# A change to a kernel

A Trainium2 kernel in Tile for eight cores. Each change is traced through the code before it is run; then its result is given, and at the end why.

## The inputs

From the reference program:

~~~python
D_MODEL = 2048
BATCH = 1
SEQ = 256
DEPTH = 1
HEAD_DIM = 128
SB_HEADS = 8
NSA_HEADS = 8
NSA_KV_GROUPS = 2
NSA_HPG = NSA_HEADS // NSA_KV_GROUPS
CMP_BLOCK = 32
CMP_STRIDE = 16
SLC_BLOCK = 64
N_SELECT = 16
WINDOW = 512
Q_BLOCK = 128
SLC_Q_BLOCK = 64
D_FF = 5632
NORM_EPS = 1e-6
NEG_INF = -1e30
FORCED_SCORE = 1e9
IN_SIZES = ([SB_HEADS * HEAD_DIM] * 3 + [NSA_HEADS * HEAD_DIM]
            + [NSA_KV_GROUPS * HEAD_DIM] * 6 + [3 * NSA_HEADS, 2 * D_MODEL])
IN_COLS = sum(IN_SIZES)
kernel_name = "hybrid_stickbreaking_nsa_macaron_block"
_drawn_inputs = setup_float32
def setup_float32(seed: int = 0) -> dict:
    key = jax.random.key(0)
    ks = jax.random.split(key, 22)
    f32 = jnp.float32
    L = DEPTH
    dense = lambda k, shape, fan_in: jax.random.normal(k, shape, f32) * fan_in ** -0.5
    gain = lambda k: 1.0 + 0.02 * jax.random.normal(k, (L, D_MODEL), f32)
    return {
        "x": jax.random.normal(ks[0], (BATCH, SEQ, D_MODEL), f32),
        "ffn1_pre_g": gain(ks[1]),
        "ffn1_w_in": dense(ks[2], (L, D_MODEL, 2 * D_FF), D_MODEL),
        "ffn1_w_out": dense(ks[3], (L, D_FF, D_MODEL), D_FF),
        "ffn1_post_g": gain(ks[4]),
        "mix_pre_g": gain(ks[5]),
        "w_in": dense(ks[6], (L, D_MODEL, IN_COLS), D_MODEL),
        "cmp_pos_k": 0.02 * jax.random.normal(ks[7], (L, CMP_BLOCK, HEAD_DIM), f32),
        "cmp_k_w1": dense(ks[8], (L, CMP_BLOCK * HEAD_DIM, HEAD_DIM), CMP_BLOCK * HEAD_DIM),
        "cmp_k_w2": dense(ks[9], (L, HEAD_DIM, HEAD_DIM), HEAD_DIM),
        "cmp_pos_v": 0.02 * jax.random.normal(ks[10], (L, CMP_BLOCK, HEAD_DIM), f32),
        "cmp_v_w1": dense(ks[11], (L, CMP_BLOCK * HEAD_DIM, HEAD_DIM), CMP_BLOCK * HEAD_DIM),
        "cmp_v_w2": dense(ks[12], (L, HEAD_DIM, HEAD_DIM), HEAD_DIM),
        "w_branch_sb": dense(ks[13], (L, SB_HEADS * HEAD_DIM, D_MODEL), SB_HEADS * HEAD_DIM),
        "w_branch_nsa": dense(ks[14], (L, NSA_HEADS * HEAD_DIM, D_MODEL), NSA_HEADS * HEAD_DIM),
        "w_out": dense(ks[15], (L, D_MODEL, D_MODEL), D_MODEL),
        "mix_post_g": gain(ks[16]),
        "ffn2_pre_g": gain(ks[17]),
        "ffn2_w_in": dense(ks[18], (L, D_MODEL, 2 * D_FF), D_MODEL),
        "ffn2_w_out": dense(ks[19], (L, D_FF, D_MODEL), D_FF),
        "ffn2_post_g": gain(ks[20]),
    }
def setup_float32(seed=0):
    import zlib
    import numpy as np
    out = dict(_drawn_inputs(seed))
    spreads = {}
    factors = {'ffn1_pre_g': 3.527,
     'ffn1_post_g': 5.35,
     'mix_pre_g': 3.046,
     'cmp_pos_k': 28.971,
     'cmp_pos_v': 27.742,
     'mix_post_g': 12.349,
     'ffn2_pre_g': 19.716,
     'ffn2_post_g': 36.948}
    for name, (base, spread) in spreads.items():
        noise = np.random.default_rng([zlib.crc32(name.encode()), seed]).standard_normal(out[name].shape)
        drawn = base * np.exp(spread * noise) if base else spread * noise
        out[name] = __import__('jax').numpy.asarray(drawn.astype(out[name].dtype))
    for name, factor in factors.items():
        out[name] = (out[name] * factor).astype(out[name].dtype)
    return out
def setup_inputs():
    return {k: jnp.asarray(v).astype(jnp.bfloat16) for k, v in setup_float32(0).items()}
~~~

## The kernel

This version passes the check below. Parts that the changes do not touch are left out, as marked.

~~~python
import numpy as np
import ml_dtypes
import concourse.bass as bass
import concourse.tile as tile
from concourse import mybir
bf = mybir.dt.bfloat16
f32 = mybir.dt.float32
A = mybir.AluOpType
AF = mybir.ActivationFunctionType
AX = mybir.AxisListType.X
ET = mybir.EngineType
NB = ml_dtypes.bfloat16
ALL = ("core_a", "core_b", "hbm")
SCALE = 128.0 ** -0.5
NEG = -1e30
EPS = 1e-6
def input_shard_spec():
    c2 = (None, None, ALL)
    c1 = (None, ALL)
    r1 = (None, ALL, None)
    return {
        "ffn2_w_out": c2, "w_branch_sb": c2, "w_branch_nsa": c2, "w_out": c2,
        "ffn1_post_g": c1, "mix_pre_g": c1, "mix_post_g": c1, "ffn2_pre_g": c1, "ffn2_post_g": c1,
        "ffn1_w_out": r1, "cmp_k_w1": r1, "cmp_v_w1": r1, "cmp_pos_k": r1, "cmp_pos_v": r1,
    }
def _common_table():
    i = np.arange(128)
    ident = np.eye(128)
    negtri = -(i[:, None] > i[None, :]).astype(np.float64)
    negones = -np.ones((128, 128))
    past = (i[:, None] < i[None, :]).astype(np.float64)
    negm = np.where(past > 0, 0.0, NEG)
    return np.concatenate([ident, negtri, negones, past, negm], axis=1).astype(NB)
def _sel_table():
    t = np.zeros((128, 4))
    for r in range(8):
        for i, w in enumerate((1.0, 1.0, 2.0, 1.0)):
            t[4 * r + i, i] = w / 2048
    return t.astype(NB)
def _head_table():
# ... lines 41 to 53 left out
    return out.astype(NB)
def kernel(tc, ins, outs):
    nc = tc.nc
    with tc.sbuf_pool(name="sb", bufs=1) as sb, tc.psum_pool(name="ps", bufs=1) as pp:
        with tc.manual_schedule(engines={ET.PE, ET.SP, ET.Activation, ET.DVE, ET.Pool}):
            _body(tc, nc, sb, pp, ins, outs)
def _body(tc, nc, sb, pp, ins, outs):
    x_in = ins["x"][0]
    out = outs[0][0]
    V, S, P = nc.vector, nc.scalar, nc.tensor
# ... lines 64 to 67 left out
    def st(shape, dt=f32, name="t", tag="", bufs=None):
        names[name] = names.get(name, 0) + 1
        return sb.tile(shape, dt, name=f"{name}_{names[name]}", tag=tag, bufs=bufs)
    def ps(tag="mm", dt=f32):
        names["ps"] = names.get("ps", 0) + 1
        n = {"mm": 4, "y": 2, "st": 2}[tag]
        return pp.tile([128, 512 if dt == f32 else 1024], dt, name=f"ps_{names['ps']}", tag="p" + tag, bufs=n)
    begun = set()
    def mm(o, l, r, start, stop):
        first = o.tensor.name not in begun
        begun.add(o.tensor.name)
        P.matmul(o, l, r, start=first, stop=stop, skip_group_check=True)
    class Stream:
        def __init__(self, items):
            self.items = items
        def fill(self, n=None):
            n = len(self.items) if n is None else n
            for it in self.items[:n]:
                it()
            self.items = self.items[n:]
# ... lines 88 to 98 left out
    pw = ps("st")
    for i in range(5):
        mm(pw[:], warm[:, 0:128], warm[:], True, True)
    nc.scalar.dma_start(out=cst[:, 128:640], in_=common[:, 128:640])
    gst2 = st([16, 128], bf, "gst2")
    row = 0
    for nm in ("ffn1_post_g", "mix_pre_g", "mix_post_g", "ffn2_pre_g"):
        nc.scalar.dma_start(out=gst2[row:row + 2, :], in_=ins[nm][0].rearrange("(k p) -> k p", p=128))
        row += 2
    for nm in ("cmp_pos_k", "cmp_pos_v"):
        nc.scalar.dma_start(out=gst2[row:row + 4, :], in_=ins[nm][0])
        row += 4
    pid = nc.sync.partition_id()
    vpid = nc.vector.partition_id()
    ident, negtri, negones = cst[:, 0:128], cst[:, 128:256], cst[:, 256:384]
    past, negm = cst[:, 384:512], cst[:, 512:640]
    eps = st([128, 1], f32, "eps")
    V.memset(eps[:], EPS)
    one = st([128, 1], f32, "one")
    V.memset(one[:], 1.0)
    sel = st([128, 4, 128], f32, "sel")
    selrow = st([128, 4], bf, "selrow")
    nc.scalar.dma_start(out=selrow[:], in_=nc.inline_tensor(_sel_table(), "sel_tab")[:, :])
    ones1f = st([128, 128], f32, "ones1f")
    V.memset(ones1f[:], 1.0)
    h1 = st([128, 16, 256], bf, "h1", tag="h8")
    queue = []
    issued = []
    WINDOW = 4
    def load(dst, src):
        d = nc.sync.dma_start(out=dst, in_=src)
        if len(issued) >= WINDOW:
            tc.add_manual_dep(d.ins, issued[-WINDOW].ins.name,
                              mybir.DependencyInfo(mybir.DependencyClass.Sync, mybir.DependencyReason.DATA),
                              reason="pace")
        issued.append(d)
        return d
    def load_wi(w_in):
        wa = st([128, 16, 2, 256], bf, "wia", tag="wia")
        v = w_in[0].rearrange("(k p) (t c) -> p k t c", p=128, t=2)
        for k in range(0, 16, 4):
            for t in range(2):
                load(wa[:, k:k + 4, t, :], v[:, k:k + 4, t, bass.ds(pid * 704, 256)])
        return wa
    def load_wb(w_in):
        wb = st([128, 16, 960], bf, "wib", tag="wib")
        v = w_in[0].rearrange("(k p) (t c) -> p k t c", p=128, t=2)
        for k in range(0, 16, 2):
            for t in range(2):
                load(wb[:, k:k + 2, t * 512:t * 512 + 448], v[:, k:k + 2, t, bass.ds(pid * 704 + 256, 448)])
        return wb
    def load_wo(w_out):
        wo = st([128, 44, 256], bf, "wo", tag="wo")
        v = w_out[0].rearrange("(r q) c -> q r c", q=704)
        for m in range(5):
            for r in range(0, 8, 4):
                load(wo[:, m * 8 + r:m * 8 + r + 4, :], v[m * 128:(m + 1) * 128, r:r + 4, :])
        v2 = w_out[0].rearrange("(j o q) c -> q j o c", q=704, o=2)
        for o in range(2):
            load(wo[o * 64:(o + 1) * 64, 40:44, :], v2[640:704, :, o, :])
        return wo
    xo = st([128, 2, 256], bf, "xo", tag="kT")
    wa1 = load_wi(ins["ffn1_w_in"])
    nc.sync.dma_start(out=xo[:], in_=x_in.rearrange("(h p) c -> p h c", p=128)[:, :, bass.ds(pid * 256, 256)])
    htab = st([128, 336], bf, "htab")
    nc.sync.dma_start(out=htab[:], in_=heads[bass.ds(pid, 1), :, :].rearrange("o p c -> p (o c)"))
    wb1 = load_wb(ins["ffn1_w_in"])
# ... lines 166 to 174 left out
    mw = ins["w_in"][0].rearrange("(k p) c -> p k c", p=128)
# ... lines 176 to 188 left out
    for i, nm in enumerate(("k", "v")):
        load(cw1[:, i], ins[f"cmp_{nm}_w1"][0].rearrange("(i d) h -> d i h", d=128))
        load(cw2[:, i], ins[f"cmp_{nm}_w2"][0])
    gpost = st([128, 256], bf, "gpost")
    nc.sync.dma_start(out=gpost[:], in_=ins["ffn2_post_g"][0].partition_broadcast(128))
    act = st([128, 48, 256], bf, "act", tag="act")
    xh1 = st([128, 2, 8, 2, 128], bf, "xh1")
    stats = [st([128, 128], f32, f"stats{i}") for i in range(4)]
    cpart = st([128, 8, 60], f32, "cpart")
    fstat = [st([128, 8, 1], f32, f"fstat{i}") for i in range(2)]
    gv = st([128, 40], f32, "gv")
    p0 = ps("st", bf)
    P.transpose(p0[:, 0:16], gst[:], ident[0:16, 0:16])
    V.tensor_copy(gv[:, 0:16], p0[:, 0:16])
    g1, gp1, gn1, gp2, gn2 = gv[:, 0:16], gv[:, 16:18], gv[:, 18:20], gv[:, 20:22], gv[:, 22:24]
    sq4 = st([128, 2, 2], f32, "sq4")
    junk = st([128, 1024], bf, "junk", tag="junk")
    for c in range(2):
        for h in range(2):
            pt = ps("mm", bf)
            for i in range(8):
                f = c * 8 + i
                P.transpose(pt[:, i * 128:(i + 1) * 128], xt[:, h, f * 128:(f + 1) * 128], ident)
            V.tensor_tensor(h1[:, c * 8:(c + 1) * 8, h * 128:(h + 1) * 128], pt[:].rearrange("p (a b) -> p a b", a=8),
                            g1[:, c * 8:(c + 1) * 8].unsqueeze(2).to_broadcast([128, 8, 128]), op=A.mult)
            S.activation(junk[:], xt[:, h, c * 1024:(c + 1) * 1024], AF.Square, accum_out=sq4[:, c, h:h + 1])
    ssum = st([128, 2], f32, "ssum")
    V.tensor_tensor(ssum[:], sq4[:, 0], sq4[:, 1], op=A.add)
    rst = st([128, 2], f32, "rst")
    S.activation(rst[:], ssum[:], AF.Ln, bias=eps[:], scale=1.0 / 2048)
    S.activation(rst[:], rst[:], AF.Exp, scale=-0.5)
    diag = st([128, 2, 128], f32, "diag", tag="xg", bufs=2)
    for h in range(2):
        V.tensor_scalar(diag[:, h], ident, rst[:, h:h + 1], None, op0=A.mult)
    R1 = st([128, 256], f32, "R1", tag="xgp", bufs=2)
    for t in stats:
        V.memset(t[:], 0.0)
    with tc.collective(replica_groups=[list(range(8))],
                       shared_outs=[act[:], xh1[:], cpart[:], *[s[:] for s in stats], *[f[:] for f in fstat]],
                       sems=60) as cc:
        nsem = [0]
        def send(dst, src, pat="R p f -> S p R f"):
            sem = cc.sems[nsem[0]]
            nsem[0] += 1
            inc = cc.remote_dma_broadcast_einops(dst, src, remote_sem=sem, repeat=pat)
            cc.wait_inc(sem, inc, acquire=[dst])
        def scatter(dst, src):
            sem = cc.sems[nsem[0]]
            nsem[0] += 1
            inc = cc.remote_dma_broadcast_einops(dst, src, remote_sem=sem, rearrange="R p S f -> S p R f")
            cc.wait_inc(sem, inc, acquire=[dst])
        def silu_mul(pg, pu, R, o, shape):
            t1 = st(shape, f32, "t1", tag="t1", bufs=2)
            V.tensor_tensor(t1[:], pg, R, op=A.mult)
            tcl = st(shape, f32, "tcl", tag="tcl", bufs=2)
            V.tensor_scalar(tcl[:], t1[:], -40.0, None, op0=A.max)
            S.activation(tcl[:], tcl[:], AF.Exp, scale=-1.0)
            S.activation(tcl[:], tcl[:], AF.Ln, bias=one[:shape[0]])
            S.activation(tcl[:], tcl[:], AF.Exp, scale=-1.0)
            t2 = st(shape, f32, "t2", tag="t2", bufs=2)
            V.tensor_tensor(t2[:], pu, R, op=A.mult)
            V.tensor_tensor(t1[:], t1[:], t2[:], op=A.mult)
            last = lambda: V.tensor_tensor(o, t1[:], tcl[:], op=A.mult)
            return last
        def unit_w(wa, wb, m, k):
            if m < 2:
                return [wa[:, k, t, m * 128:(m + 1) * 128] for t in range(2)]
            if m < 5:
                return [wb[:, k, t * 512 + (m - 2) * 128:t * 512 + (m - 1) * 128] for t in range(2)]
            return [wb[:, k, 384:512]]
        def join_rest(wb, k=0, n=16):
            V.tensor_copy(wb[:, k:k + n, 448:512], wb[:, k:k + n, 896:960])
        def unit_mm(pu, wa, wb, m, rhs, T, ks):
            for k in ks:
                for t, w in enumerate(unit_w(wa, wb, m, k)):
                    mm(pu[:, t * T:(t + 1) * T], w, rhs(k), k == 0, k == 15)
        def silu_own(pu, m):
            if m < 5:
                silu_mul(pu[:, 0:256], pu[:, 256:512], R1[:], act[:, 40 + m], [128, 256])()
            else:
                silu_mul(pu[0:64, 0:256], pu[64:128, 0:256], R1[0:64], act[0:64, 45], [64, 256])()
        pending = []
        def flush():
            while pending:
                pending.pop(0)()
        def unit_out(pu, m, R, T, off):
            if m < 5:
                a = st([128, T], bf, "au", tag="au", bufs=3)
                last = silu_mul(pu[:, 0:T], pu[:, T:2 * T], R, a[:], [128, T])
                dst = act[:, m * 8:(m + 1) * 8, off:off + T]
            else:
                a = st([64, T], bf, "ar", tag="ar", bufs=2)
                last = silu_mul(pu[0:64, 0:T], pu[64:128, 0:T], R[0:64], a[:], [64, T])
                dst = act[0:64, 40:48, off:off + T]
            flush()
            def done():
                last()
                send(dst, a[:])
            pending.append(done)
        def stack_rem(off, T):
            v = act[:, 40:48, off:off + T].rearrange("p (j o) t -> p o j t", o=2)
            V.tensor_copy(v[64:128, 0], v[0:64, 1])
        def wrow(kk):
            return kk if kk < 40 else 40 + (kk - 40) // 2
        def unit_ks(m):
            return range(m * 8, m * 8 + 8) if m < 5 else range(40, 48, 2)
        V.memset(act[64:128, 45], 0.0)
        rhs1 = lambda k: h1[:, k, :]
        pu = [ps("y"), ps("y")]
        for k0 in range(0, 16, 4):
            for m in range(2):
                unit_mm(pu[m], wa1, wb1, m, rhs1, 256, range(k0, k0 + 4))
            if k0 == 8:
                pR = ps("st")
                for h in range(2):
                    mm(pR[:, h * 128:(h + 1) * 128], ones1f[:], diag[:, h], True, True)
                S.copy(R1[:], pR[:, 0:256])
        for m in range(2):
            silu_own(pu[m], m)
        pu = {m: ps("mm") for m in (5, 2, 3, 4)}
        for k0 in range(0, 8, 2):
            for m in (2, 3, 4):
                unit_mm(pu[m], wa1, wb1, m, rhs1, 256, (k0, k0 + 1))
        join_rest(wb1)
        for m in (2, 5, 3, 4):
            unit_mm(pu[m], wa1, wb1, m, rhs1, 256, range(0 if m == 5 else 8, 16))
            silu_own(pu[m], m)
        wm = st([128, 16, 2, 256], bf, "wm", tag="wia")
        for b in range(2):
            for k in range(0, 16, 4):
                load(wm[:, k:k + 4, b, :], mw[:, k:k + 4, bass.ds(pid * 256 + 5656 + b * 2048, 256)])
        wbr = st([128, 2, 8, 256], bf, "wbr", tag="x8")
        for b, nm in enumerate(("w_branch_sb", "w_branch_nsa")):
            for k in range(0, 8, 4):
                load(wbr[:, b, k:k + 4], ins[nm][0].rearrange("(k p) c -> p k c", p=128)[:, k:k + 4])
        wov = st([128, 16, 256], bf, "wov", tag="h8")
        for k in range(0, 16, 4):
            load(wov[:, k:k + 4], ins["w_out"][0].rearrange("(k p) c -> p k c", p=128)[:, k:k + 4])
        p0 = ps("st", bf)
        P.transpose(p0[:, 0:16], gst2[:], ident[0:16, 0:16])
        V.tensor_copy(gv[:, 16:32], p0[:, 0:16])
        V.tensor_scalar(gv[:, 16:18], gv[:, 16:18], 0.5, None, op0=A.mult)
        V.tensor_copy(sel[:], selrow[:].unsqueeze(2).to_broadcast([128, 4, 128]))
        po = ps("st", bf)
        for h in range(2):
            for c in range(2):
                P.transpose(po[:, (c * 2 + h) * 128:(c * 2 + h + 1) * 128], xo[:, h, c * 128:(c + 1) * 128], ident)
        xown = st([128, 2, 256], f32, "xown", tag="xres", bufs=2)
        V.tensor_copy(xown[:].rearrange("p a b -> p (a b)"), po[:, 0:512])
        def bc2(ap):
            return ap.unsqueeze(1).to_broadcast([128, 2, 128])
# ... lines 340 to 344 left out
        class Bd:
            def __init__(self, h, sidx, gp, gn, xprev, xdst, xh):
# ... lines 347 to 350 left out
                self.xg = st([128, 2, 128], f32, "xg", tag="xg", bufs=2)
                self.xgp = st([128, 2, 128], f32, "xgp", tag="xgp", bufs=2)
                self.xsq = st([128, 2, 128], bf, "xsq", tag="xsq", bufs=2)
                if h == 0:
                    V.tensor_tensor(wcol[:, 0:2, 1:2], gp.unsqueeze(2), gp.unsqueeze(2), op=A.mult)
                for c in range(2):
                    V.tensor_scalar(self.xg[:, c], self.xprev[:, c], gn[:, c:c + 1], None, op0=A.mult)
                    V.tensor_scalar(self.xgp[:, c], self.xprev[:, c], gp[:, c:c + 1], None, op0=A.mult)
                S.activation(self.xsq[:], self.xprev, AF.Square)
            def squares(self, y):
                self.y = y = y[:, 0:256].rearrange("p (c t) -> p c t", c=2)
                self.sq = st([128, 2, 128], bf, "sq", tag="sq", bufs=2)
                S.activation(self.sq[:], y, AF.Square)
                self.xy = st([128, 2, 128], bf, "xy", tag="xy", bufs=2)
                V.tensor_tensor(self.xy[:], y, self.xgp[:], op=A.mult)
            def rows(self):
                p = ps("st")
                for c in range(2):
                    mm(p[:, 0:128], wcol[:, 3], self.xsq[:, c], c == 0, False)
                for c in range(2):
                    mm(p[:, 0:128], wcol[:, c], self.sq[:, c], False, False)
                for c in range(2):
                    mm(p[:, 0:128], wcol[:, 2], self.xy[:, c], False, c == 1)
                r = st([4, 128], f32, "srow", tag="srow", bufs=2)
                V.tensor_copy(r[:], p[0:4, 0:128])
                send(self.s[0:32, :], r[:], "R p f -> S (R p) f")
                self.t = st([128, 2, 128], f32, "bt", tag="bt", bufs=2)
                self.tg = st([128, 2, 128], f32, "btg", tag="btg", bufs=2)
                for c in range(2):
                    V.tensor_scalar(self.tg[:, c], self.y[:, c], self.gp[:, c:c + 1], self.gn[:, c:c + 1], op0=A.mult, op1=A.mult)
                for c in range(2):
                    V.tensor_scalar(self.t[:, c], self.y[:, c], self.gp[:, c:c + 1], None, op0=A.mult)
            def apply(self):
                p = ps("st")
                for i in range(4):
                    mm(p[:, i * 128:(i + 1) * 128], sel[:, i], self.s[:], True, True)
                r = st([128, 128], f32, "br", tag="br", bufs=2)
                S.activation(r[:], p[:, 0:128], AF.Ln, bias=eps[:])
                S.activation(r[:], r[:], AF.Exp, scale=-0.5)
                V.tensor_tensor(self.tg[:], self.tg[:], bc2(r[:]), op=A.mult)
                xb = st([128, 2, 128], bf, "xb", tag="xb", bufs=2)
                V.tensor_tensor(xb[:], self.tg[:], self.xg[:], op=A.add)
                send(self.xh, xb[:].rearrange("p c t -> p (c t)"))
                u = st([128, 128], f32, "bu", tag="bu", bufs=2)
                V.tensor_tensor(u[:], p[:, 128:256], r[:], op=A.mult)
                V.tensor_tensor(u[:], u[:], p[:, 256:384], op=A.add)
                V.tensor_tensor(u[:], u[:], r[:], op=A.mult)
                V.tensor_tensor(u[:], u[:], p[:, 384:512], op=A.add)
                V.tensor_scalar(u[:], u[:], 0.0, None, op0=A.max)
                self.R = st([128, 128], f32, "Rn", tag="Rn", bufs=2)
                S.activation(self.R[:], u[:], AF.Ln, bias=eps[:])
                S.activation(self.R[:], self.R[:], AF.Exp, scale=-0.5)
                V.tensor_tensor(self.t[:], self.t[:], bc2(r[:]), op=A.mult)
                V.tensor_tensor(self.x, self.t[:], self.xprev, op=A.add)
            def rtok(self):
                Rt = st([128, 1], f32, "Rt", tag="Rt", bufs=2)
                j = st([128, 128], f32, "rj", tag="bu", bufs=2)
                V.scalar_tensor_tensor(j[:], self.R[:], 1.0, ident, op0=A.mult, op1=A.mult, accum_out=Rt[:])
                return Rt
        yrecv = [act[:, 8 * h:8 * h + 8] for h in range(2)]
        ysend = [act[:, 16 + 8 * h:24 + 8 * h] for h in range(2)]
        def part_mm(bank, h, g, ks):
            out = []
            for k in ks:
                for c in range(4):
                    out.append(lambda k=k, c=c: mm(bank[:, c * 128:(c + 1) * 128], wo1[:, k, g * 512 + c * 128:g * 512 + (c + 1) * 128],
                                                   act[:, 40 + k, h * 128:(h + 1) * 128], False, False))
            return Stream(out)
        def part_out(bank, h, g):
            dst = ysend[h][:, 2 * g:2 * g + 2].rearrange("p s f -> p (s f)")
            (V.tensor_copy if g % 2 else S.copy)(dst, bank[:])
            if g == 3:
                scatter(yrecv[h], ysend[h])
        def part_sum(h):
            y = ps("y")
            for r in range(8):
                mm(y[:, 0:256], ident, yrecv[h][:, r], r == 0, r == 7)
            return y
        x1 = st([128, 2, 256], f32, "x1", tag="xres", bufs=2)
        xhf = lambda h: xh1[:, h].rearrange("p r c t -> p r (c t)")
        bdA = Bd(0, 0, gp1, gn1, xown, x1, xhf(0))
        bdB = Bd(1, 1, gp1, gn1, xown, x1, xhf(1))
        ko = (0, 1, 2, 5, 3, 4)
        b0, b1 = ps("y"), ps("y")
        part_mm(b0, 0, 0, ko[:5]).fill()
        part_mm(b1, 0, 1, ko[:5]).fill()
        part_mm(b0, 0, 0, ko[5:]).fill()
        part_out(b0, 0, 0)
        part_mm(b1, 0, 1, ko[5:]).fill()
        part_out(b1, 0, 1)
        for g in (2, 3):
            bk = ps("mm")
            part_mm(bk, 0, g, ko).fill()
            part_out(bk, 0, g)
        for g in (0, 1):
            bk = ps("mm")
            part_mm(bk, 1, g, ko).fill()
            part_out(bk, 1, g)
        yA = part_sum(0)
        bdA.squares(yA)
        bk = ps("mm")
        m = part_mm(bk, 1, 2, ko)
        m.fill(10)
        bdA.rows()
        m.fill()
        part_out(bk, 1, 2)
        bk = ps("mm")
        part_mm(bk, 1, 3, ko).fill()
        part_out(bk, 1, 3)
        bdA.apply()
        yB = part_sum(1)
        bdB.squares(yB)
        bdB.rows()
        wb2 = load_wb(ins["ffn2_w_in"])
        wo2 = load_wo(ins["ffn2_w_out"])
        qn = st([128, 256], bf, "qn")
        ks = st([128, 256], bf, "ks")
        qs = st([128, 256], bf, "qs")
        vsb = st([128, 2, 128], bf, "vsb")
        gall = st([128, 2, 3], f32, "gall")
        mg = st([128, 2, 4, 128], f32, "mg", tag="mg")
        Rm = [None, None]
        def xk(h, k):
            return xh1[:, h, k // 2, k % 2, :]
        def feat(pt, i, h):
            return Stream([lambda k=k: mm(pt[:, i * 128:(i + 1) * 128], wq[:, k, i, :], xk(h, k), k == 0, k == 15)
                           for k in range(16)])
        def sigm(dst, l):
            V.tensor_scalar(l, l, -40.0, None, op0=A.max)
            S.activation(l, l, AF.Exp, scale=-1.0)
            S.activation(l, l, AF.Ln, bias=one[:])
            S.activation(dst, l, AF.Exp, scale=-1.0)
        kva = [act[:, 0 + 6 * h:6 + 6 * h, :].rearrange("p a b -> p (a b)").rearrange("p (r f) -> p r f", r=8) for h in range(2)]
        oall = [[act[:, 12 + 4 * (2 * b + h):16 + 4 * (2 * b + h), :].rearrange("p a b -> p (a b)").rearrange("p (r f) -> p r f", r=8)
                 for h in range(2)] for b in range(2)]
        mga = [act[:, 28 + 8 * h:36 + 8 * h, :].rearrange("p r (c t) -> p r c t", c=2) for h in range(2)]
        def tokmaj(h, pt):
            return Stream([lambda k=k: mm(pt[:, 0:216], xk(h, k), wt[:, k, :], k == 0, k == 15) for k in range(16)])
        def kv_out(h, pq, pt, R, Rt):
            kvp = st([128, 192], bf, "kvp", tag="kvp", bufs=2)
            V.tensor_tensor(kvp[:, 0:128], pq[:, 0:128], R[:], op=A.mult)
            V.tensor_scalar(kvp[:, 128:192], pt[:, 128:192], Rt[:], None, op0=A.mult)
            send(kva[h], kvp[:])
            V.tensor_scalar(vsb[:, h], pt[:, 0:128], Rt[:], None, op0=A.mult)
            gl = st([128, 24], f32, "gl", tag="gl", bufs=2)
            V.tensor_scalar(gl[:], pt[:, 192:216], Rt[:], None, op0=A.mult)
            return gl
        def gate_out(h, gl):
            sigm(gl[:], gl[:])
            V.tensor_tensor(gl[:], gl[:], htab[:, 288 + 24 * h:312 + 24 * h], op=A.mult)
            V.tensor_reduce(gall[:, h], gl[:].rearrange("p (b h) -> p b h", b=3), axis=AX, op=A.add)
        def q_out(h, pq, R):
            s = slice(h * 128, (h + 1) * 128)
            V.scalar_tensor_tensor(qs[:, s], pq[:, 384:512], SCALE, R[:], op0=A.mult, op1=A.mult)
            V.tensor_tensor(ks[:, s], pq[:, 256:384], R[:], op=A.mult)
            V.scalar_tensor_tensor(qn[:, s], pq[:, 128:256], SCALE, R[:], op0=A.mult, op1=A.mult)
        def merge_mm(h, pt):
            return Stream([lambda i=i, k=k: mm(pt[:, i * 128:(i + 1) * 128], wm[:, k, i // 2, (i % 2) * 128:(i % 2 + 1) * 128],
                                               xk(h, k), k == 0, k == 15) for i in range(4) for k in range(16)])
        def merge_out(h, pt, R):
            V.tensor_tensor(mg[:, h], pt[:].rearrange("p (i t) -> p i t", i=4),
                            R[:].unsqueeze(1).to_broadcast([128, 4, 128]), op=A.mult)
            sigm(mg[:, h], mg[:, h])
        osb = st([128, 2, 128], bf, "osb")
        ons = st([128, 2, 128], bf, "ons")
        class SB:
            def __init__(self, h):
                self.h = h
                self.blk = [(h, True)] + ([(0, False)] if h else [])
                self.n = len(self.blk) * 128
            def z(self):
                self.pz = ps("mm")
                for i, (kh, _) in enumerate(self.blk):
                    mm(self.pz[:, i * 128:(i + 1) * 128], ks[:, kh * 128:(kh + 1) * 128],
                       qs[:, self.h * 128:(self.h + 1) * 128], True, True)
                a = st([128, self.n], f32, "sba", tag=f"sba{self.h}")
                S.activation(a[:], self.pz[:, 0:self.n], AF.Abs)
                S.activation(a[:], a[:], AF.Exp, scale=-1.0)
                S.activation(a[:], a[:], AF.Ln, bias=one[:])
                V.scalar_tensor_tensor(a[:], self.pz[:, 0:self.n], 0.0, a[:], op0=A.max, op1=A.add)
                self.L = st([128, self.n], bf, "sbl", tag=f"sbl{self.h}")
                V.tensor_tensor(self.L[:, 0:128], a[:, 0:128], past, op=A.mult)
                if self.h:
                    V.tensor_copy(self.L[:, 128:256], a[:, 128:256])
                V.tensor_tensor(self.pz[:, 0:self.n], self.pz[:, 0:self.n], a[:], op=A.subtract)
            def suffix(self):
                for i, (_, dg) in enumerate(self.blk):
                    o = self.pz[:, i * 128:(i + 1) * 128]
                    mm(o, negtri, self.L[:, i * 128:(i + 1) * 128], False, False)
                    if dg:
                        mm(o, ident, negm, False, True)
                    else:
                        mm(o, negones, self.L[:, 0:128], False, True)
                self.w = st([128, self.n], bf, "sbw", tag=f"sbw{self.h}")
                S.activation(self.w[:], self.pz[:, 0:self.n], AF.Exp)
            def pv(self):
                p = ps("y")
                for i, (kh, _) in enumerate(self.blk):
                    mm(p[:, 0:128], vsb[:, kh], self.w[:, i * 128:(i + 1) * 128], i == 0, i == len(self.blk) - 1)
                V.tensor_copy(osb[:, self.h], p[:, 0:128])
                send(oall[0][self.h], osb[:, self.h])
        kT = st([128, 2, 256], bf, "kT", tag="kT")
        vT = st([128, 2, 4, 64], bf, "vT")
        vg = vpid // 4
        def own_kv(h):
            V.tensor_copy(kT[:, :, h * 128:(h + 1) * 128], kva[h][:, bass.ds(vg * 4 + 2, 2), 0:128])
            V.tensor_copy(vT[:, h], kva[h][:, bass.ds(vg * 4, 4), 128:192])
        blk = st([128, 2, 4, 2, 15], bf, "blk")
        kcT = st([128, 16], bf, "kcT")
        vc = st([128, 128], bf, "vc")
        gg = st([128, 2, 128], bf, "gg")
        V.memset(gg[:], 0.0)
        full = st([128, 2, 2, 256], bf, "kvfull", tag="junk")
        def gather(h):
            src = kva[h].rearrange("p (g s) f -> p g s f", g=2)
            for s in range(2):
                V.tensor_copy(full[:, s, :, h * 128:(h + 1) * 128], src[:, :, s, 0:128])
        def compress():
            for s in range(2):
                for i in range(4):
                    V.tensor_scalar(blk[:, s, i], full[:, s, :, bass.ds(vpid * 4 + i, 15, 16)],
                                    gv[:, 24 + s * 4 + i:25 + s * 4 + i], None, op0=A.add)
        def compress_mm():
            p = ps("st")
            for s in range(2):
                for i in range(4):
                    mm(p[:, s * 30:(s + 1) * 30], cw1[:, s, i, :], blk[:, s, i].rearrange("p g c -> p (g c)"), i == 0, i == 3)
            c = st([128, 60], f32, "cp")
            V.tensor_copy(c[:], p[:, 0:60])
            send(cpart[:], c[:])
        def compress_act():
            u = st([128, 2, 15], f32, "cu")
            for s in range(2):
                V.tensor_reduce(u[:, s], cpart[:, :, bass.ds(vg * 15 + s * 30, 15)].rearrange("p r c -> p c r"), axis=AX, op=A.add)
            w = st([128, 2, 15], f32, "cw")
            V.tensor_tensor(w[:], u[:], u[:], op=A.mult)
            V.tensor_scalar(w[:], w[:], 0.044715, 1.0, op0=A.mult, op1=A.add)
            V.tensor_tensor(w[:], w[:], u[:], op=A.mult)
            V.tensor_scalar(w[:], w[:], 1.5957691216057308, -40.0, op0=A.mult, op1=A.max)
            S.activation(w[:], w[:], AF.Exp, scale=-1.0)
            S.activation(w[:], w[:], AF.Ln, bias=one[:])
            S.activation(w[:], w[:], AF.Exp, scale=-1.0)
            V.tensor_tensor(gg[:, :, 0:15], u[:], w[:], op=A.mult)
        def compress_w2():
            p = ps("st")
            mm(p[:, 0:15], cw2[:, 0], gg[:, 0, 0:15], True, True)
            mm(p[:, 128:256], gg[:, 1, :], cw2[:, 1], True, True)
            V.tensor_copy(kcT[:, 0:15], p[:, 0:15])
            V.tensor_copy(vc[:], p[:, 128:256])
        class NSA:
            def __init__(self, h):
                self.h = h
                self.n = 128 * (h + 1)
                self.q = qn[:, h * 128:(h + 1) * 128]
                self.nm = st([128, 3], f32, "nm", tag=f"nm{h}")
                self.sm = st([128, 3], f32, "sm", tag=f"sm{h}")
                self.pr = st([128, 2, 256], bf, "pr", tag="pr", bufs=2)
                self.pc = st([128, 128], bf, "pc", tag=f"pc{h}")
                V.memset(self.pc[:], 0.0)
                self.D = st([128, 3, 128], bf, "D", tag=f"D{h}")
                self.pT = st([128, 5, 128], bf, "pT", tag=f"pT{h}")
            def scores(self):
                n = self.n
                p = ps("mm")
                for b in range(2):
                    mm(p[:, b * 256:b * 256 + n], self.q, kT[:, b, 0:n], True, False)
                    mm(p[:, b * 256:b * 256 + n], ident, htab[:, 256 - n:256], False, True)
                v = p[:].rearrange("p (b k) -> p b k", b=2)[:, :, 0:n]
                V.tensor_reduce(self.nm[:, 1:3], v, axis=AX, op=A.max, negate=True)
                for b in range(2):
                    S.activation(self.pr[:, b, 0:n], v[:, b], AF.Exp, bias=self.nm[:, b + 1:b + 2], accum_out=self.sm[:, b + 1:b + 2])
            def cscores(self):
                p = ps("st")
                mm(p[:, 0:15], self.q, kcT[:, 0:15], True, False)
                mm(p[:, 0:15], ident, htab[:, 256 + 16 * self.h:271 + 16 * self.h], False, True)
                V.tensor_reduce(self.nm[:, 0:1], p[:, 0:15], axis=AX, op=A.max, negate=True)
                S.activation(self.pc[:, 0:15], p[:, 0:15], AF.Exp, bias=self.nm[:, 0:1], accum_out=self.sm[:, 0:1])
            def dmat(self, bs):
                r = st([128, 3], f32, "rr", tag="rr", bufs=2)
                V.reciprocal(r[:, bs], self.sm[:, bs])
                V.tensor_tensor(r[:, bs], r[:, bs], gall[:, self.h, bs], op=A.mult)
                for b in range(bs.start, bs.stop):
                    V.tensor_scalar(self.D[:, b], ident, r[:, b:b + 1], None, op0=A.mult)
            def trans(self):
                p = ps("mm")
                nb = self.h + 1
                for b in range(2):
                    for k in range(nb):
                        i = b * nb + k
                        mm(p[:, i * 128:(i + 1) * 128], self.pr[:, b, k * 128:(k + 1) * 128], self.D[:, b + 1], True, True)
                V.tensor_copy(self.pT[:, 0:2 * nb].rearrange("p a b -> p (a b)"), p[:, 0:256 * nb])
            def ctrans(self):
                p = ps("st")
                mm(p[:, 0:128], self.pc[:], self.D[:, 0], True, True)
                V.tensor_copy(self.pT[:, 4], p[:, 0:128])
            def pv1(self):
                self.po = ps("y")
                nb = self.h + 1
                for b in range(2):
                    for k in range(nb):
                        mm(self.po[:, 0:128], vT[:, k, 2 * b:2 * b + 2, :].rearrange("p a b -> p (a b)"),
                           self.pT[:, b * nb + k], b == 0 and k == 0, False)
            def pv2(self):
                mm(self.po[:, 0:128], vc[:], self.pT[:, 4], False, True)
                V.tensor_copy(ons[:, self.h], self.po[:, 0:128])
                send(oall[1][self.h], ons[:, self.h])
        sA, sB = SB(0), SB(1)
        nA, nB = NSA(0), NSA(1)
        pqA, ptA = ps("mm"), ps("mm")
        feat(pqA, 0, 0).fill()
        tokmaj(0, ptA).fill()
        RA = bdA.R
        glA = kv_out(0, pqA, ptA, RA, bdA.rtok())
        f = feat(pqA, 1, 0)
        f.fill(8)
        bdB.apply()
        f.fill()
        feat(pqA, 2, 0).fill()
        gate_out(0, glA)
        feat(pqA, 3, 0).fill()
        q_out(0, pqA, RA)
        pqB, ptB = ps("mm"), ps("mm")
        feat(pqB, 0, 1).fill()
        sA.z()
        tokmaj(1, ptB).fill()
        RB = bdB.R
        glB = kv_out(1, pqB, ptB, RB, bdB.rtok())
        own_kv(0)
        gather(0)
        sA.suffix()
        f = feat(pqB, 1, 1)
        f.fill(8)
        nA.scores()
# ... lines 684 to 686 left out
        nA.dmat(slice(1, 3))
        feat(pqB, 2, 1).fill()
        f = feat(pqB, 3, 1)
        f.fill(8)
        nA.trans()
        f.fill()
        q_out(1, pqB, RB)
        gather(1)
        compress()
        own_kv(1)
        pgA = ps("mm")
        mA = merge_mm(0, pgA)
        mA.fill(12)
        sB.z()
        nA.pv1()
        mA.fill(16)
        compress_mm()
        nB.scores()
        mA.fill(8)
        sB.suffix()
        mA.fill(16)
        sB.pv()
        nB.dmat(slice(1, 3))
        mA.fill()
        pgB = ps("mm")
        mB = merge_mm(1, pgB)
        nB.trans()
        compress_act()
        mB.fill(16)
        nB.pv1()
        compress_w2()
        mB.fill(6)
        nA.cscores()
        nB.cscores()
        nA.dmat(slice(0, 1))
        nB.dmat(slice(0, 1))
        mB.fill(16)
        nA.ctrans()
        nB.ctrans()
        mB.fill(5)
        nA.pv2()
        nB.pv2()
        merge_out(0, pgA, RA)
        mB.fill()
        merge_out(1, pgB, RB)
        wa2 = load_wi(ins["ffn2_w_in"])
        pb = [ps("mm"), ps("mm")]
        def branch_mm(b, h):
            for c in range(2):
                i = b * 2 + c
                for k in range(8):
                    mm(pb[h][:, i * 128:(i + 1) * 128], wbr[:, b, k, c * 128:(c + 1) * 128], oall[b][h][:, k], k == 0, k == 7)
        def merged(h):
            V.tensor_tensor(mg[:, h], mg[:, h], pb[h][:].rearrange("p (i t) -> p i t", i=4), op=A.mult)
            m = st([128, 256], bf, "mgd", tag="mgd", bufs=2)
            mv = mg[:, h].rearrange("p i t -> p (i t)")
            V.tensor_tensor(m[:], mv[:, 0:256], mv[:, 256:512], op=A.add)
            send(mga[h].rearrange("p r c t -> p r (c t)"), m[:])
        def proj(h):
            y = ps("y")
            for k in range(16):
                for c in range(2):
                    mm(y[:, c * 128:(c + 1) * 128], wov[:, k, c * 128:(c + 1) * 128], mga[h][:, k // 2, k % 2, :], k == 0, k == 15)
            return y
        xh2 = xh1
        x2 = st([128, 2, 256], f32, "x2", tag="xres", bufs=2)
        xhf2 = lambda h: xh2[:, h].rearrange("p r c t -> p r (c t)")
        bdA = Bd(0, 2, gp2, gn2, x1, x2, xhf2(0))
        bdB = Bd(1, 3, gp2, gn2, x1, x2, xhf2(1))
        branch_mm(0, 0)
        branch_mm(0, 1)
# ... lines 758 to 761 left out
        yA = proj(0)
        bdA.squares(yA)
        bdA.rows()
        yB = proj(1)
# ... lines 766 to 768 left out
        def xk2(h):
            return lambda k: xh2[:, h, k // 2, k % 2, :]
        def ffn2_unit(h, m):
            pm = ps("mm")
            unit_mm(pm, wa2, wb2, m, xk2(h), 128, range(16))
            return pm
        join_rest(wb2)
        pm0 = ps("mm")
# ... lines 777 to 783 left out
        RB = bdB.R
# ... lines 785 to 794 left out
                    p = ps("st")
# ... lines 796 to 814 left out
        def finish(h, yg):
            r = st([128, 1], f32, "fr", tag="fr", bufs=2)
            V.tensor_reduce(r[:], fstat[h][:].rearrange("p r o -> p o r"), axis=AX, op=A.add)
            S.activation(r[:], r[:], AF.Ln, bias=eps[:], scale=1.0 / 2048)
            S.activation(r[:], r[:], AF.Exp, scale=-0.5)
            fo = st([128, 256], bf, "fo", tag="fo", bufs=2)
            V.scalar_tensor_tensor(fo[:], yg[:], r[:], xtok[:, h], op0=A.mult, op1=A.add)
            send(fin[h], fo[:])
            nc.sync.dma_start(out=out[h * 128:(h + 1) * 128, :], in_=fin[h].rearrange("p r f -> p (r f)"))
# ... lines 824 to 830 left out
~~~

## The check

Each version is built for the chip and then run in the instruction-level simulator with its race detector on. The run must end, and the outputs must be finite and agree with the reference within bounds. A version can fail by a data race, a semaphore race, a deadlock, NaN or inf, wrong values, a read of memory that it has not written, or a refusal by the build. The simulator fills memory that was never written with NaN and refuses most reads of bytes that still belong to an earlier tile. Tile gives a tile its slot at its first write; tiles of one tag take their slots in the order in which the code first writes them, while other ready work may be reordered; a deadlock over slots is found when the kernel is built.

## Change 1, to the kernel above

~~~diff
--- before.py
+++ after.py
@@ -124,11 +124,11 @@
     h1 = st([128, 16, 256], bf, "h1", tag="h8")
     queue = []
     issued = []
-    WINDOW = 4
     def load(dst, src):
         d = nc.sync.dma_start(out=dst, in_=src)
-        if len(issued) >= WINDOW:
-            tc.add_manual_dep(d.ins, issued[-WINDOW].ins.name,
+        n = 4 if len(issued) < 36 else 3
+        if len(issued) >= n:
+            tc.add_manual_dep(d.ins, issued[-n].ins.name,
                               mybir.DependencyInfo(mybir.DependencyClass.Sync, mybir.DependencyReason.DATA),
                               reason="pace")
         issued.append(d)
@@ -262,11 +262,12 @@
             for k in ks:
                 for t, w in enumerate(unit_w(wa, wb, m, k)):
                     mm(pu[:, t * T:(t + 1) * T], w, rhs(k), k == 0, k == 15)
-        def silu_own(pu, m):
+        def silu_own(pu, m, hs=(0, 2)):
+            a, b = hs[0] * 128, hs[1] * 128
             if m < 5:
-                silu_mul(pu[:, 0:256], pu[:, 256:512], R1[:], act[:, 40 + m], [128, 256])()
+                silu_mul(pu[:, a:b], pu[:, 256 + a:256 + b], R1[:, a:b], act[:, 40 + m, a:b], [128, b - a])()
             else:
-                silu_mul(pu[0:64, 0:256], pu[64:128, 0:256], R1[0:64], act[0:64, 45], [64, 256])()
+                silu_mul(pu[0:64, a:b], pu[64:128, a:b], R1[0:64, a:b], act[0:64, 45, a:b], [64, b - a])()
         pending = []
         def flush():
             while pending:
@@ -292,6 +293,8 @@
             return kk if kk < 40 else 40 + (kk - 40) // 2
         def unit_ks(m):
             return range(m * 8, m * 8 + 8) if m < 5 else range(40, 48, 2)
+        gg = st([128, 2, 128], bf, "gg")
+        pcs = [st([128, 128], bf, f"pc{h}") for h in range(2)]
         V.memset(act[64:128, 45], 0.0)
         rhs1 = lambda k: h1[:, k, :]
         pu = [ps("y"), ps("y")]
@@ -305,25 +308,6 @@
                 S.copy(R1[:], pR[:, 0:256])
         for m in range(2):
             silu_own(pu[m], m)
-        pu = {m: ps("mm") for m in (5, 2, 3, 4)}
-        for k0 in range(0, 8, 2):
-            for m in (2, 3, 4):
-                unit_mm(pu[m], wa1, wb1, m, rhs1, 256, (k0, k0 + 1))
-        join_rest(wb1)
-        for m in (2, 5, 3, 4):
-            unit_mm(pu[m], wa1, wb1, m, rhs1, 256, range(0 if m == 5 else 8, 16))
-            silu_own(pu[m], m)
-        wm = st([128, 16, 2, 256], bf, "wm", tag="wia")
-        for b in range(2):
-            for k in range(0, 16, 4):
-                load(wm[:, k:k + 4, b, :], mw[:, k:k + 4, bass.ds(pid * 256 + 5656 + b * 2048, 256)])
-        wbr = st([128, 2, 8, 256], bf, "wbr", tag="x8")
-        for b, nm in enumerate(("w_branch_sb", "w_branch_nsa")):
-            for k in range(0, 8, 4):
-                load(wbr[:, b, k:k + 4], ins[nm][0].rearrange("(k p) c -> p k c", p=128)[:, k:k + 4])
-        wov = st([128, 16, 256], bf, "wov", tag="h8")
-        for k in range(0, 16, 4):
-            load(wov[:, k:k + 4], ins["w_out"][0].rearrange("(k p) c -> p k c", p=128)[:, k:k + 4])
         p0 = ps("st", bf)
         P.transpose(p0[:, 0:16], gst2[:], ident[0:16, 0:16])
         V.tensor_copy(gv[:, 16:32], p0[:, 0:16])
@@ -381,11 +365,12 @@
                 for c in range(2):
                     V.tensor_scalar(self.t[:, c], self.y[:, c], self.gp[:, c:c + 1], None, op0=A.mult)
             def apply(self):
-                p = ps("st")
-                for i in range(4):
+                p1, p = ps("st"), ps("st")
+                mm(p1[:, 0:128], sel[:, 0], self.s[:], True, True)
+                for i in range(1, 4):
                     mm(p[:, i * 128:(i + 1) * 128], sel[:, i], self.s[:], True, True)
                 r = st([128, 128], f32, "br", tag="br", bufs=2)
-                S.activation(r[:], p[:, 0:128], AF.Ln, bias=eps[:])
+                S.activation(r[:], p1[:, 0:128], AF.Ln, bias=eps[:])
                 S.activation(r[:], r[:], AF.Exp, scale=-0.5)
                 V.tensor_tensor(self.tg[:], self.tg[:], bc2(r[:]), op=A.mult)
                 xb = st([128, 2, 128], bf, "xb", tag="xb", bufs=2)
@@ -407,6 +392,26 @@
                 j = st([128, 128], f32, "rj", tag="bu", bufs=2)
                 V.scalar_tensor_tensor(j[:], self.R[:], 1.0, ident, op0=A.mult, op1=A.mult, accum_out=Rt[:])
                 return Rt
+        x1 = st([128, 2, 256], f32, "x1", tag="xres", bufs=2)
+        xhf = lambda h: xh1[:, h].rearrange("p r c t -> p r (c t)")
+        bdA = Bd(0, 0, gp1, gn1, xown, x1, xhf(0))
+        bdB = Bd(1, 1, gp1, gn1, xown, x1, xhf(1))
+        V.memset(gg[:], 0.0)
+        for t in pcs:
+            V.memset(t[:], 0.0)
+        pu = {m: ps("mm") for m in (5, 2, 3, 4)}
+        for k0 in range(0, 8, 2):
+            for m in (2, 3, 4):
+                unit_mm(pu[m], wa1, wb1, m, rhs1, 256, (k0, k0 + 1))
+        join_rest(wb1)
+        def unit_half(m, h):
+            a = h * 128
+            for k in range(0 if m == 5 else 8, 16):
+                for t, w in enumerate(unit_w(wa1, wb1, m, k)):
+                    mm(pu[m][:, t * 256 + a:t * 256 + a + 128], w, h1[:, k, a:a + 128], False, False)
+            silu_own(pu[m], m, (h, h + 1))
+        for m in (2, 5, 3, 4):
+            unit_half(m, 0)
         yrecv = [act[:, 8 * h:8 * h + 8] for h in range(2)]
         ysend = [act[:, 16 + 8 * h:24 + 8 * h] for h in range(2)]
         def part_mm(bank, h, g, ks):
@@ -426,10 +431,6 @@
             for r in range(8):
                 mm(y[:, 0:256], ident, yrecv[h][:, r], r == 0, r == 7)
             return y
-        x1 = st([128, 2, 256], f32, "x1", tag="xres", bufs=2)
-        xhf = lambda h: xh1[:, h].rearrange("p r c t -> p r (c t)")
-        bdA = Bd(0, 0, gp1, gn1, xown, x1, xhf(0))
-        bdB = Bd(1, 1, gp1, gn1, xown, x1, xhf(1))
         ko = (0, 1, 2, 5, 3, 4)
         b0, b1 = ps("y"), ps("y")
         part_mm(b0, 0, 0, ko[:5]).fill()
@@ -439,28 +440,40 @@
         part_mm(b1, 0, 1, ko[5:]).fill()
         part_out(b1, 0, 1)
         for g in (2, 3):
-            bk = ps("mm")
+            bk = ps("y")
             part_mm(bk, 0, g, ko).fill()
             part_out(bk, 0, g)
-        for g in (0, 1):
+        for m in (2, 5, 3, 4):
+            unit_half(m, 1)
+        wm = st([128, 16, 2, 256], bf, "wm", tag="wia")
+        for b in range(2):
+            for k in range(0, 16, 4):
+                load(wm[:, k:k + 4, b, :], mw[:, k:k + 4, bass.ds(pid * 256 + 5656 + b * 2048, 256)])
+        wbr = st([128, 2, 8, 256], bf, "wbr", tag="x8")
+        for b, nm in enumerate(("w_branch_sb", "w_branch_nsa")):
+            for k in range(0, 8, 4):
+                load(wbr[:, b, k:k + 4], ins[nm][0].rearrange("(k p) c -> p k c", p=128)[:, k:k + 4])
+        wov = st([128, 16, 256], bf, "wov", tag="h8")
+        for k in range(0, 16, 4):
+            load(wov[:, k:k + 4], ins["w_out"][0].rearrange("(k p) c -> p k c", p=128)[:, k:k + 4])
+        yA = part_sum(0)
+        bdA.squares(yA)
+        b0, b1 = ps("mm"), ps("mm")
+        m = part_mm(b0, 1, 0, ko[:5])
+        m.fill(10)
+        bdA.rows()
+        m.fill()
+        m = part_mm(b1, 1, 1, ko[:5])
+        part_mm(b0, 1, 0, ko[5:]).fill()
+        part_out(b0, 1, 0)
+        m.fill()
+        part_mm(b1, 1, 1, ko[5:]).fill()
+        part_out(b1, 1, 1)
+        bdA.apply()
+        for g in (2, 3):
             bk = ps("mm")
             part_mm(bk, 1, g, ko).fill()
             part_out(bk, 1, g)
-        yA = part_sum(0)
-        bdA.squares(yA)
-        bk = ps("mm")
-        m = part_mm(bk, 1, 2, ko)
-        m.fill(10)
-        bdA.rows()
-        m.fill()
-        part_out(bk, 1, 2)
-        bk = ps("mm")
-        part_mm(bk, 1, 3, ko).fill()
-        part_out(bk, 1, 3)
-        bdA.apply()
-        yB = part_sum(1)
-        bdB.squares(yB)
-        bdB.rows()
         wb2 = load_wb(ins["ffn2_w_in"])
         wo2 = load_wo(ins["ffn2_w_out"])
         qn = st([128, 256], bf, "qn")
@@ -558,8 +571,6 @@
         blk = st([128, 2, 4, 2, 15], bf, "blk")
         kcT = st([128, 16], bf, "kcT")
         vc = st([128, 128], bf, "vc")
-        gg = st([128, 2, 128], bf, "gg")
-        V.memset(gg[:], 0.0)
         full = st([128, 2, 2, 256], bf, "kvfull", tag="junk")
         def gather(h):
             src = kva[h].rearrange("p (g s) f -> p g s f", g=2)
@@ -605,8 +616,7 @@
                 self.nm = st([128, 3], f32, "nm", tag=f"nm{h}")
                 self.sm = st([128, 3], f32, "sm", tag=f"sm{h}")
                 self.pr = st([128, 2, 256], bf, "pr", tag="pr", bufs=2)
-                self.pc = st([128, 128], bf, "pc", tag=f"pc{h}")
-                V.memset(self.pc[:], 0.0)
+                self.pc = pcs[h]
                 self.D = st([128, 3, 128], bf, "D", tag=f"D{h}")
                 self.pT = st([128, 5, 128], bf, "pT", tag=f"pT{h}")
             def scores(self):
@@ -657,8 +667,15 @@
         sA, sB = SB(0), SB(1)
         nA, nB = NSA(0), NSA(1)
         pqA, ptA = ps("mm"), ps("mm")
-        feat(pqA, 0, 0).fill()
-        tokmaj(0, ptA).fill()
+        f = feat(pqA, 0, 0)
+        f.fill(4)
+        yB = part_sum(1)
+        bdB.squares(yB)
+        f.fill()
+        t = tokmaj(0, ptA)
+        t.fill(2)
+        bdB.rows()
+        t.fill()
         RA = bdA.R
         glA = kv_out(0, pqA, ptA, RA, bdA.rtok())
         f = feat(pqA, 1, 0)
@@ -669,6 +686,8 @@
         gate_out(0, glA)
         feat(pqA, 3, 0).fill()
         q_out(0, pqA, RA)
+        pgA = ps("mm")
+        merge_mm(0, pgA).fill()
         pqB, ptB = ps("mm"), ps("mm")
         feat(pqB, 0, 1).fill()
         sA.z()
@@ -694,40 +713,35 @@
         gather(1)
         compress()
         own_kv(1)
-        pgA = ps("mm")
-        mA = merge_mm(0, pgA)
-        mA.fill(12)
+        pgB = ps("mm")
+        mB = merge_mm(1, pgB)
+        mB.fill(6)
         sB.z()
         nA.pv1()
-        mA.fill(16)
+        mB.fill(10)
         compress_mm()
         nB.scores()
-        mA.fill(8)
+        mB.fill(8)
         sB.suffix()
-        mA.fill(16)
+        mB.fill(10)
         sB.pv()
         nB.dmat(slice(1, 3))
-        mA.fill()
-        pgB = ps("mm")
-        mB = merge_mm(1, pgB)
+        mB.fill(10)
         nB.trans()
         compress_act()
-        mB.fill(16)
+        merge_out(0, pgA, RA)
+        mB.fill(10)
         nB.pv1()
         compress_w2()
-        mB.fill(6)
         nA.cscores()
         nB.cscores()
         nA.dmat(slice(0, 1))
         nB.dmat(slice(0, 1))
-        mB.fill(16)
+        mB.fill()
         nA.ctrans()
         nB.ctrans()
-        mB.fill(5)
         nA.pv2()
         nB.pv2()
-        merge_out(0, pgA, RA)
-        mB.fill()
         merge_out(1, pgB, RB)
         wa2 = load_wi(ins["ffn2_w_in"])
         pb = [ps("mm"), ps("mm")]
~~~

### Trace

1. Hunks in order.
   - `load`: pacing distance becomes 4 for the first 36 loads, then 3.
   - `silu_own`: takes `hs`, working on columns `a:b` of `pu`, `R1` and `act`.
   - `gg` and `pcs` are created early; their memsets move.
   - The whole-width units 2, 5, 3, 4 and the `wm`, `wbr`, `wov` loads leave their place.
   - `apply`: one "st" bank becomes two, `p1` and `p`.
   - `x1`, `bdA`, `bdB` move ahead of units 2 to 5; `unit_half` runs half 0.
   - Half-0 parts g=2, 3 use tag "y"; half 1 of the units, the loads, `part_sum(0)` and half-1 parts follow.
   - `part_sum(1)`, `bdB.squares`, `bdB.rows` move into `feat`/`tokmaj`.
   - `pgA` is filled whole before `pqB`; `mB` is spread over the attention steps.

2. Pacing. At load 36, `n` is 3 and the edge goes to `issued[-3]`, load 33, issued earlier on the same SP queue. Load 3 has no edge (`len(issued)` is 3, below 4). Every edge points backwards, so no cycle comes from this.

3. `unit_half` and accumulation. Does half 1 of unit 2 lose its partial sum? `mm` passes `start=first` by tile name. `pu[2]` was begun at k=0, columns 0:256; columns 256:512 then meet clear bits and overwrite. Trips k=8..15 in half 0 write columns 0:128 and 256:384, in half 1 columns 128:256 and 384:512, all adding. For `pu[5]`, the first write is half 0, k=0 with start, columns 0:128; columns 128:256 meet clear bits in half 1 and overwrite. The Trainium skill's PSUM page says `first_mm` clears the whole bank's bits and a flagless matmul overwrites where clear, so the sums hold.

4. Shapes in `silu_own`. With h=1, a=128, b=256: `pu[:, 128:256]`, `pu[:, 384:512]`, `R1[:, 128:256]`, `act[:, 40 + m, 128:256]`, tile [128,128]. For m=5 the up half is `pu[64:128, 128:256]` with `R1[0:64, 128:256]`: one input in PSUM, one in SBUF. VectorE may read one tensor from PSUM, so these are legal.

5. The moved `Bd` construction: who holds its slots? `__init__` is partly left out, but its printed lines include `self.xg` with `tag="xg", bufs=2` and `self.xgp` with `tag="xgp", bufs=2`. Two earlier tiles share those tags: `diag` (tag "xg") and `R1 = st([128, 256], f32, "R1", tag="xgp", bufs=2)`. Both `R1` and `xgp` take 1024 bytes a partition.

6. Tag "xg". `diag` is last read by the `pR` matmuls at `k0 == 8`, before the constructors. First writes are `diag`, `bdA.xg`, `bdB.xg`; the third takes `diag`'s slot, whose readers are already issued on PE. That closes.

7. Tag "xgp". First writes in code order:
   - `R1`, by `S.copy(R1[:], pR[:, 0:256])`: first slot.
   - `bdA.xgp`, by `V.tensor_scalar(self.xgp[:, c], ...)`: second slot.
   - `bdB.xgp`, by the same line in the second constructor: needs a released slot.

   Can `bdA.xgp` be released? Its reader is `V.tensor_tensor(self.xy[:], y, self.xgp[:], op=A.mult)` in `bdA.squares(yA)`, called after half 1 of the units. Can `R1` be released? Units 0 and 1 have read it, but `silu_own(pu[m], m, (h, h + 1))` in `unit_half` reads it for units 2, 5, 3, 4, both halves, all later in the code than `bdB = Bd(1, 1, ...)`.

8. Does DVE order close the ring? `bdB.xgp` is written by VectorE. The remaining readers of `R1` are VectorE `tensor_tensor` instructions inside `silu_mul`, and `bdA.xgp`'s reader is VectorE too. `tc.manual_schedule(engines={... ET.DVE ...})` names VectorE, so its stream follows the code. The write of `bdB.xgp` heads the queue and waits for instructions behind it. The skill's PSUM page calls VectorE's queue strict FIFO. Neither tile can be freed before it.

9. Was this held off before? In the version before, all calls of `silu_own` came ahead of `bdA` and `bdB`, so `R1` was finished and its slot went to `bdB.xgp`. The move removes exactly that order. `xsq` has two slots and no other printed user, and "xres" holds only `xown` and `x1`, which fit its two; "xgp" alone is short by one.

10. Remaining places, PSUM "mm". Four `pu`, then `b0`, `b1` and two `bk`, then `pqA`, `ptA`, `pgA`. `pqB`, `pzA` and `ptB` join `pgA` once `q_out(0)` and `kv_out(0)` have freed the earlier pair: four live. `nA.scores` can take `ptB`'s slot after `kv_out(1)`. Later `pgA`, `pgB`, `pzB` and `nB.scores` make four, and `nB.trans` follows the Exps that free two. Each wait points backwards.

11. PSUM "y" and "st". `b0`, `b1`, two `bk`, `yA`, `yB` each follow a copy or `rows` that frees a bank. `nA.pv1` and `nB.pv1` hold both "y" banks until `pv2`, with no "y" tile between. `apply` needs both "st" banks; `rows` freed its bank by `V.tensor_copy(r[:], p[0:4, 0:128])`. `p` is read only in columns 128:512, all written.

12. Received rows. `kva[1]` is `act[:, 6:12]` and overlaps `yrecv[1]`, `act[:, 8:16]`. It is sent after `bdB.apply`, which needs every core's `rows`, and these follow that core's `part_sum(1)`. `wm` and `wov` are first written after the last reads of `wa1` and `h1`. `gg` and both `pc` are zeroed ahead of their use.

13. Weighing. The "xgp" shortage does not depend on timing: three tiles are live in two slots, and the third's writer stands ahead of every releasing reader on one in-order engine. Nothing else traced fails earlier. The forecast is a deadlock over slots, which should be found when the kernel is built, before any value is computed.

Verdict before the run: it deadlocks (chance of passing: 4 in 100).

### Result

The version deadlocked.

~~~text
concourse.bass_interp.DeadlockException: Deadlock detected!
Tile xgp_2_417 (needed by I-420, InstTensorScalarPtr from kernel.py::342) is waiting for a slot of tag 'xgp' of pool 'sb' (bufs=2); all of that tag's slots are held by R1_1_285, xgp_1_408.
Tile wov_1_816 (needed by I-817, InstDMACopy from kernel.py::128) is waiting for a slot of tag 'h8' of pool 'sb' (bufs=1); all of that tag's slots are held by h1_1_141.
If the tiles on a line above must be live at the same time, raise bufs= for their tag or give some of them another tag.
Core 0, ins I-421, InstTensorScalarPtr from kernel.py::341 deadlocked waiting for instruction I-420, InstTensorScalarPtr from kernel.py::342 to start in instruction I-421
Core 0, ins I-422, InstTensorScalarPtr from kernel.py::342 deadlocked waiting for instruction I-421, InstTensorScalarPtr from kernel.py::341 to start in instruction I-422
Core 0, ins I-424, InstMemset from kernel.py::399 deadlocked waiting for instruction I-422, InstTensorScalarPtr from kernel.py::342 to start in instruction I-424
Core 0, ins I-425, InstMemset from kernel.py::401 deadlocked waiting for instruction I-424, InstMemset from kernel.py::399 to start in instruction I-425
Core 0, ins I-426, InstMemset from kernel.py::401 deadlocked waiting for instruction I-425, InstMemset from kernel.py::401 to start in instruction I-426
Core 0, ins I-479, InstTensorCopy from kernel.py::260 deadlocked waiting for instruction I-426, InstMemset from kernel.py::401 to start in instruction I-479
Core 0, ins I-497, InstTensorTensor from kernel.py::242 deadlocked waiting for instruction I-479, InstTensorCopy from kernel.py::260 to start in instruction I-497
Core 0, ins I-499, InstTensorScalarPtr from kernel.py::244 deadlocked waiting for instruction I-497, InstTensorTensor from kernel.py::242 to complete in instruction I-499
[cut]
~~~

## Trying a fix

Step 7, with step 8, found this. The message's `xgp_2_417`, needed by I-420, is `bdB.xgp`; `R1_1_285` and `xgp_1_408` (`bdA.xgp`) hold the two slots. The repair must put `bdB` behind `R1`'s last reader. The `wov_1_816` line follows, since `h1_1_141` waits for unfinished units.

~~~diff
--- before.py
+++ after.py
@@ -396,5 +396,4 @@
         xhf = lambda h: xh1[:, h].rearrange("p r c t -> p r (c t)")
         bdA = Bd(0, 0, gp1, gn1, xown, x1, xhf(0))
-        bdB = Bd(1, 1, gp1, gn1, xown, x1, xhf(1))
         V.memset(gg[:], 0.0)
         for t in pcs:
@@ -446,4 +445,5 @@
         for m in (2, 5, 3, 4):
             unit_half(m, 1)
+        bdB = Bd(1, 1, gp1, gn1, xown, x1, xhf(1))
         wm = st([128, 16, 2, 256], bf, "wm", tag="wia")
         for b in range(2):
~~~

After `unit_half(m, 1)` every printed read of `R1` stands earlier on VectorE, so `bdB.xgp` can take its slot. `bdB` is first used in `squares(yB)`, later still. No tile is added, so the SBUF total stays. The PSUM tags recount to at most four "mm", two "y" and two "st". The remaining risk is a race or slot wait in later reordered code, hidden until now, or something in the left-out constructor lines. Chance of passing: 83 in 100.

The patched version passed the check.

The run confirms that `bdB.xgp` gets a slot, and the check found no second fault; the patched version was not run on a chip. That the repair "must put `bdB` behind `R1`'s last reader" was too strict: as the message says, a larger `bufs=` or another tag for one of the tiles also removes the slot wait, if the memory suffices. It cures the fault, and `R1` stays in "xgp". It gives up the early place of `bdB`: its `xg` products and `xsq` square, which did not need `R1`'s slot, now also follow half 1 of the units. No other printed tag shows this shortage.

## Why change 1 failed

A slot stays held until its tile's last use, read or write, and a write that needs it must not stand ahead of that use on an engine kept in code order. The rule comes from the message and the code, with VectorE listed in `manual_schedule`. Before the change, every `silu_own` stood ahead of the `Bd` constructors. A deadlock over slots is found when the kernel is built, so nothing reaches a chip.

The trace in hindsight. The forecast was right. Steps 7 and 8 decided it. Step 8's FIFO citation concerns the engine queue; the code order that binds here comes from `manual_schedule`.

Step 9 is false in ""xres" holds only `xown` and `x1`": `x2` also uses "xres", as a third tile, later in the code. Step 11 is inexact twice, without effect on the verdict: the first `b0` and `b1` take "y" banks freed by the `silu_mul` products of units 0 and 1, not by a copy or `rows`, and "with no "y" tile between" holds only from `nB.pv1` on, since `sB.pv` takes and frees a "y" bank between `nA.pv1` and `nB.pv1`.

The wait of `wov` on `h1` is a consequence that step 12 did not foresee. The patched version passed with the rest of the reordering in place, which agrees with step 13 that nothing else traced fails. Steps 5 to 7 used the printed part of the partly left-out `__init__`.

To carry over. When a constructor that writes tagged tiles is moved ahead of later uses, count the live tiles of each tag at that point, including differently named ones such as `R1`, and check whether the releasing readers sit behind the new write on the same in-order engine, or wait for it through work on other engines. If they do, move the write, raise `bufs=` or change a tag.
